# A change to a kernel

A Trainium2 kernel in Tile. Each change is traced through the code before it is run; then its result is given, and at the end why.

## The inputs

From the reference program:

~~~python
D_MODEL = 1024
BATCH = 1
SEQ = 1024
DEPTH = 1
RET_HEADS = 4
RET_DK = 256
RET_DV = 512
RET_CHUNK = 128
RET_QK_W = RET_HEADS * RET_DK
RET_V_W = RET_HEADS * RET_DV
ATT_GROUPS = ((128, 1), (512, 4), (2048, 16))
N_ATT_GROUPS = len(ATT_GROUPS)
ATT_HEADS_PER_GROUP = 4
ATT_HEAD_DIM = 128
ATT_GROUP_W = ATT_HEADS_PER_GROUP * ATT_HEAD_DIM
N_ATT_HEADS = N_ATT_GROUPS * ATT_HEADS_PER_GROUP
REL_BUCKETS = 32
REL_MAX_DIST = 2048
D_FF = 4 * D_MODEL
N_BRANCHES = 2
RMS_EPS = 1e-6
GN_EPS = 1e-5
ROPE_BASE = 10000.0
IN_SIZES = ([RET_QK_W, RET_QK_W, RET_V_W, RET_V_W]
            + [ATT_GROUP_W] * (3 * N_ATT_GROUPS)
            + [D_MODEL] * N_BRANCHES)
IN_COLS = sum(IN_SIZES)
IN_OFFSETS = [sum(IN_SIZES[:i + 1]) for i in range(len(IN_SIZES) - 1)]
kernel_name = "hybrid_retention_dilated_attn_block"
_drawn_inputs = setup_inputs
def setup_inputs(seed: int = 0) -> dict:
    key = jax.random.key(seed)
    ks = jax.random.split(key, 18)
    nrm = jax.random.normal
    f32 = jnp.float32
    return {
        "x": nrm(ks[0], (BATCH, SEQ, D_MODEL), f32),
        "c": nrm(ks[1], (BATCH, D_MODEL), f32),
        "w_ada": nrm(ks[2], (DEPTH, D_MODEL, 6 * D_MODEL), f32) * D_MODEL ** -0.5,
        "b_ada": nrm(ks[3], (DEPTH, 6 * D_MODEL), f32) * 0.02,
        "norm1_g": 1.0 + 0.02 * nrm(ks[4], (DEPTH, D_MODEL), f32),
        "w_in": nrm(ks[5], (DEPTH, D_MODEL, IN_COLS), f32) * D_MODEL ** -0.5,
        "rel_bias": nrm(ks[6], (REL_BUCKETS, N_ATT_HEADS), f32) * 0.5,
        "ret_gn_g": 1.0 + 0.02 * nrm(ks[7], (DEPTH, RET_V_W), f32),
        "ret_gn_b": 0.02 * nrm(ks[8], (DEPTH, RET_V_W), f32),
        "w_ret_out": nrm(ks[9], (DEPTH, RET_V_W, D_MODEL), f32) * RET_V_W ** -0.5,
        "w_att_out": nrm(ks[10], (DEPTH, ATT_GROUP_W, D_MODEL), f32) * ATT_GROUP_W ** -0.5,
        "w_o": nrm(ks[11], (DEPTH, D_MODEL, D_MODEL), f32) * D_MODEL ** -0.5,
        "norm2_g": 1.0 + 0.02 * nrm(ks[12], (DEPTH, D_MODEL), f32),
        "w_ff1": nrm(ks[13], (DEPTH, D_MODEL, D_FF), f32) * D_MODEL ** -0.5,
        "w_ff2": nrm(ks[14], (DEPTH, D_FF, D_MODEL), f32) * D_FF ** -0.5,
        "norm_f_g": 1.0 + 0.02 * nrm(ks[15], (D_MODEL,), f32),
    }
def setup_inputs(seed=0):
    import zlib
    import numpy as np
    out = dict(_drawn_inputs(seed))
    spreads = {}
    factors = {'norm1_g': 5.291,
     'ret_gn_g': 21.418,
     'ret_gn_b': 21.525,
     'norm2_g': 13.749,
     'norm_f_g': 21.063,
     'rel_bias': 14.762}
    for name, (base, spread) in spreads.items():
        noise = np.random.default_rng([zlib.crc32(name.encode()), seed]).standard_normal(out[name].shape)
        drawn = base * np.exp(spread * noise) if base else spread * noise
        out[name] = __import__('jax').numpy.asarray(drawn.astype(out[name].dtype))
    for name, factor in factors.items():
        out[name] = (out[name] * factor).astype(out[name].dtype)
    return out
~~~

## The kernel

This version passes the check below. Parts that the changes do not touch are left out, as marked.

~~~python
import itertools
import math
from contextlib import ExitStack
import numpy as np
import concourse.bass as bass
import concourse.tile as tile
from concourse import mybir
from concourse._compat import with_exitstack
F32 = mybir.dt.float32
F32R = mybir.dt.float32r
AF = mybir.ActivationFunctionType
ALU = mybir.AluOpType
AX = mybir.AxisListType
P = 128
# ... lines 15 to 44 left out
class Steps:
# ... lines 46 to 49 left out
    def mark(self):
        self.marks.append(sum(len(loads) for loads, _, _ in self.steps))
    def add(self, body, loads=(), manual=False):
        self.steps.append((list(loads), body, manual))
    def run(self, pre):
# ... lines 55 to 70 left out
        def prepare(s, room, only=False):
# ... lines 72 to 74 left out
            while len(results[s]) < len(loads):
# ... lines 76 to 80 left out
                elif only:
# ... lines 82 to 84 left out
                results[s].append(prep(raws.pop(state["used"])))
# ... lines 86 to 102 left out
                        room -= weights_of(t)
                        if len(results[t]) < len(self.steps[t][0]):
                            break
                body(*args)
@with_exitstack
def block_kernel(ctx, tc, io, stop=None, dbg=None):
    nc = tc.nc
    ctx.enter_context(tc.manual_schedule())
    def fv(t):
        return t.bitcast(F32)
    dram = ctx.enter_context(tc.tile_pool(name="dram", bufs=1, space=bass.MemoryType.DRAM))
    cst = ctx.enter_context(tc.tile_pool(name="cst", bufs=1))
    wraw = ctx.enter_context(tc.tile_pool(name="wraw", bufs=3))
    whl = ctx.enter_context(tc.tile_pool(name="whl", bufs=3))
    PS = {}
    def banks(single):
        if PS:
            PS["ctx"].close()
        PS["i"] = PS.get("i", 0) + 1
        PS["ctx"] = ExitStack()
        PS["p"] = PS["ctx"].enter_context(tc.tile_pool(name=f"psum{PS['i']}", bufs=2, space=bass.MemoryType.PSUM,
                                                       reuse_waits="tile"))
        PS["n"] = 8 if single else 4
    banks(True)
    def ps_mm(name):
        return PS["p"].tile([P, 2, 512], F32, tag="mm", bufs=2, name=name)
    def ps_s(name, shape=(P, 512)):
        return PS["p"].tile(list(shape), F32, tag="s", bufs=PS["n"], name=name)
    vec = cst.tile([P, VC_W], F32, name="vec")
    ct = cst.tile([P, CS_W], F32, name="ct")
    mods = cst.tile([P, 48], F32, name="mods")
    a1 = cst.tile([P, NK], F32, name="a1")
    a2 = cst.tile([P, NK], F32, name="a2")
    dsh = cst.tile([P, NK // 2], F32, name="dsh")
    pad = cst.tile([P, 2 * NK], F32, name="ng2")
    ng2 = pad[:, :NK]
    gnt = cst.tile([P, 64], F32, name="gnt")
    gnv = gnt[:, :32], gnt[:, 32:]
    ident = ct[:, CS_ID:CS_ID + P]
    ones = ct[:, CS_ONE:CS_ONE + 1]
    mhalf = ct[:, CS_MH:CS_MH + 8]
    SH1, SC1, G1, SH2, SC2, G2 = (8 * i for i in range(6))
    steps = Steps(nc, wraw, 3)
    def split_w(raw):
        hi = whl.tile([P, 1024], F32R, tag="wh", name=raw.name + "h")
        lo = whl.tile([P, 1024], F32R, tag="wl", name=raw.name + "l")
        nc.scalar.copy(hi, raw)
        nc.vector.tensor_sub(lo, raw, fv(hi))
        return hi, lo
    split_w.weight = True
    def mm3(outs, w, xs, first, last, skip=False):
        wh, wl = w
        for o, (xh, xl) in zip(outs, xs):
            nc.tensor.matmul(o, wl, xh, start=first, stop=False, skip_group_check=skip)
        for o, (xh, xl) in zip(outs, xs):
            nc.tensor.matmul(o, wh, xl, start=False, stop=False, skip_group_check=skip)
        for o, (xh, xl) in zip(outs, xs):
            nc.tensor.matmul(o, wh, xh, start=False, stop=last, skip_group_check=skip)
    def wk(w, k):
        return w[0][:, k * P:(k + 1) * P], w[1][:, k * P:(k + 1) * P]
    ORDER = ("11", "s1", "s3", "s2", "12", "22", "s4")
    OPERAND = {"11": "11", "12": "21", "s1": "t1", "s2": "t2", "s3": "t3", "22": "t4", "s4": "22"}
    BANK = {"11": 0, "12": 0, "s1": 1, "s4": 1, "s2": 2, "s3": 3, "22": 3}
    class Blocks:
        def __init__(self, name, operands, slots, kept, place, sums, temps, out):
# ... lines 168 to 174 stand in the diff
                b21, b22 = self.raw[q, 2][:, :512], self.raw[q, 2][:, 512:]
                if self.low and self.low[:2] == (q, {"s2": "s1", "s4": "s2"}.get(n)):
                    self.flush()
                if n[0] == "s":
                    if n == "s1":
                        self.s[q] = self.sums(f"{self.name}s{q}")
                    src = self.s[q][:, int(n == "s3")]
                    x, y = {"s1": (b21, b22), "s2": (src, b11), "s3": (b21, b11), "s4": (src, b12)}[n]
                    nc.vector.tensor_add(src, x, y)
                else:
                    src = {"11": b11, "12": b12, "22": b22}[n]
                kind = self.slots.pop(0)
                t = self.place(kind, f"{self.name}w{q}{n}")
                nc.scalar.copy(t[:, :512], src)
                self.flush()
                self.low = q, n, t, src
                self.w[q, n] = t, kind
        def flush(self):
            if self.low:
                _, _, t, src = self.low
                self.low = None
                nc.vector.tensor_sub(t[:, 512:], src, fv(t[:, :512]))
        def mm(self, q, n, ms=range(4)):
            if self.low and self.low[:2] == (q, n):
                self.flush()
            bank = BANK[n]
            ps = self.ps.setdefault(q, [None] * 4)
            if ps[bank] is None:
                ps[bank] = ps_s(f"{self.name}p{q}{bank}")
            t, kind = self.w[q, n]
            for m in ms:
                mm3([ps[bank]], (t[:, m * P:m * P + P], t[:, 512 + m * P:512 + m * P + P]), [self.x[OPERAND[n], m]],
                    m == 0 and n not in ("12", "s4", "22"), m == 3, True)
            if ms[-1] == 3 and self.kept(kind):
                self.slots.append(kind)
        def post(self, q, n):
            a, d, b, c = self.ps[q]
            if n == "11":
                self.t[q] = self.temps(f"{self.name}t{q}")
# ... lines 214 to 220 stand in the diff
            elif n == "12":
                self.out(q, "11", a)
            elif n == "22":
                self.out(q, "21", c, u)
            elif n == "s4":
                self.out(q, "12", u, d)
        def run(self, items, sums, before=lambda q, n: None, after=lambda q, n: None, ahead=()):
            items_ahead = lambda i: i + 1 < len(items) and items[i + 1][1] in ahead
            for i, (q, n) in enumerate(items):
                before(q, n)
                self.mm(q, n)
                if n in ahead:
                    self.post(q, n)
                while sums and len(self.slots) > 1:
# ... lines 235 to 241 stand in the diff
    right0 = r0.enter_context(tc.tile_pool(name="right0", bufs=1, side="right"))
    cb = right0.tile([P, 1024], F32, name="cb")
    hpool_ctx = ExitStack()
    hpool = hpool_ctx.enter_context(tc.tile_pool(name="hpool", bufs=1))
    hh = [hpool.tile([P, S], F32R, name=f"hh{k}") for k in range(NK)]
    hl = [hpool.tile([P, S], F32R, name=f"hl{k}") for k in range(NK)]
    def halves(h, l):
        return [(h[:, :512], l[:, :512]), (h[:, 512:], l[:, 512:])]
    hx = [halves(hh[k], hl[k]) for k in range(NK)]
    decay = right0.tile([P, H * C], F32, name="decay")
    cs = right0.tile([P, 2, S], F32, name="cossin")
    x_ctx = ExitStack()
    xpool = x_ctx.enter_context(tc.tile_pool(name="xpool", bufs=1, reuse_waits="tile"))
    def x4(name, dt=F32):
        return xpool.tile([P, 1024], dt, tag="x", bufs=26, name=name)
    xt = [x4(f"xt{k}") for k in range(NK)]
    rb1 = x4("rb1")
    onehot = [x4("onehot0"), x4("onehot1")]
    rows = [x4("rows"), onehot[1][:, 384:]]
    brow_d = [dram.tile([12, 384], F32, name=f"browd{g}") for g in range(3)]
    bias_d = [[dram.tile([P, 384], F32, name=f"biasd{g}_{a}") for a in range(4)] for g in range(3)]
    early = {}
    def early_load(k):
        for i in (SC1 + k, SH1 + k):
            early[i] = x4(f"em{i}")
            nc.sync.dma_start(early[i], io["w_ada"][i])
        nc.sync.dma_start(xt[k], io["xT"][k])
    def rstd_rows(acc, name, pool, meanwhile=None):
        nb = acc.shape[1] // P
        ss = ps_s(name + "ss")
        for b in range(nb):
            nc.tensor.matmul(ss[:, b:b + 1], acc[:, b * P:(b + 1) * P], ones, start=True, stop=True)
        if meanwhile:
            meanwhile()
        return rstd_of(ss[:, :nb], name, pool)
    def rstd_of(ss, name, pool):
        nb = ss.shape[1]
        rs = pool.tile([P, 8], F32, tag="rs", bufs=2, name=name + "rs")
        nc.vector.tensor_scalar(rs[:, :nb], ss, 1.0 / D, RMS_EPS, op0=ALU.mult, op1=ALU.add)
        nc.gpsimd.tensor_tensor(rs[:, :nb], rs[:, :nb], mhalf[:, :nb], op=ALU.pow)
        return rs
    def rstd_bcast(rs, b0, nb, name):
        rb = ps_s(name + "rb")
        for b in range(nb):
            nc.tensor.matmul(rb[:, b * P:(b + 1) * P], rs[:, b0 + b:b0 + b + 1].to_broadcast([P, P]),
                             ident, start=True, stop=True)
        return rb[:, :nb * P]
    bs1 = xpool.tile([P, NK], F32, name="bs1")
    rel = xpool.tile([P, 12], F32, name="rel")
    dsh1 = xpool.tile([P, NK // 2], F32, name="dsh1")
    ss1 = xpool.tile([P, NK], F32, name="ss1")
    first = {"lows": []}
    def bias_cut(t, g):
        return t[0][:, 384 * g:384 * g + 384] if g < 2 else t[1][:, :384]
    def startup(issue, prepare, limits):
        limits = iter(limits)
        first["release"] = lambda: issue(next(limits))
        crow, orow = x4("crow")[:1], x4("orow")[:1, :P]
        nc.vector.memset(rel[32:33], 1.0)
        nc.vector.memset(orow, 1.0)
        nc.sync.dma_start(crow, io["c"])
        xn = [x4(f"xn{b}") for b in range(NC)]
        for b in range(NC):
            nc.sync.dma_start(xn[b], io["x"][b])
            if b == 1:
# ... lines 307 to 334 left out
        first["lows"].pop(0)()
        mod1(1, (SH1,))
    def bias_rows(g):
# ... lines 338 to 340 left out
        nc.scalar.copy(r, ps)
# ... lines 342 to 411 left out
        shape, dt, bufs = R_SMALL[n]
# ... lines 413 to 416 left out
    yt_d = {n: dram.tile([P, 8, 512], F32, name=f"y{n}") for n in ("t1", "t2", "t3", "t4")}
    YB = ("11", "12", "21", "22")
    WN = ("11", "12", "22", "s1", "s2", "s3", "s4")
    wv_d = {n: [dram.tile([P, 1024], F32, name=f"wrv{n}{j}") for j in range(4)] for n in WN}
    ws_d = {n: [dram.tile([P, 1024], F32, name=f"wro{n}{j}") for j in range(4)] for n in WN}
    WB = {"s1": 2, "s3": 2, "11": 0, "12": 1, "22": 3}
    copies = [(d, src, n, j) for d, src in ((wv_d, "w_rv"), (ws_d, "w_ret_out"))
              for ns in (("s1", "s3"), ("11",), ("12",), ("22",)) for j in range(4) for n in ns]
    def copy_block():
        if copies:
            d, src, n, j = copies.pop(0)
            nc.sync.dma_start(d[n][j], io[src][WB[n], j])
            if n == "s3":
                quarter_sums(d, io[src], j)
    def quarter_sums(d, src, j):
        s1, s2, s3, s4 = (d[f"s{i}"][j] for i in (1, 2, 3, 4))
        def add(out, x):
            nc.gpsimd.dma_start(out, x, accum_op=ALU.add, max_dma_last_dim=8192)
        add(s1, src[3, j])
        add(s3, src[0, j])
        nc.gpsimd.dma_start(s2, s1)
        add(s2, src[0, j])
        nc.gpsimd.dma_start(s4, s2)
        add(s4, src[1, j])
# ... lines 441 to 448 left out
    def result_sums():
# ... lines 450 to 452 left out
        dma_sum(yt_d["t2"], yt_d["t1"], b22)
        dma_sum(yt_d["t4"], yt_d["t2"], b21)
# ... lines 455 to 458 left out
    def fetch(i):
# ... lines 460 to 462 left out
        elif i == 0:
# ... lines 464 to 477 left out
    def jit_qk(i):
# ... lines 479 to 484 left out
        nc.scalar.copy(t[:, 0], src)
        nc.gpsimd.tensor_sub(t[:, 1], src, fv(t[:, 0]))
        hd["j", i] = t
    def s_kt(i):
# ... lines 489 to 503 left out
        nc.scalar.copy(sm, ps[:, :C])
        nc.vector.tensor_add(sm, sm, ps[:, C:2 * C])
        nc.vector.tensor_mul(sm, sm, decay[:, h * C:(h + 1) * C])
        nc.scalar.copy(smh, sm)
# ... lines 508 to 515 left out
    def on_T(h, c):
        po = ps_s(f"oT{h}{c}", (P, 4, P))
        on = hd["o", h, c]
        if c == 0:
            hd["on", h] = [etile(f"on{h}{e}") for e in range(4)]
        for e in range(4):
            nc.tensor.transpose(po[:, e, :], on[:, e * P:(e + 1) * P], ident)
        for e in range(4):
            nc.scalar.copy(hd["on", h][e][:, c * C:(c + 1) * C], po[:, e, :])
# ... lines 525 to 535 left out
    def chunk(h, c, ahead, w=None):
# ... lines 537 to 551 left out
        if c < NC - 1:
            kh, kl = hd["k", g]
            for i in range(2):
                kv = ps_s(f"kv{h}{c}{i}")
                mm3([kv], (kh[:, i, :], kl[:, i, :]), [(vh, vl)], True, True)
                kvs.append(kv)
# ... lines 558 to 565 left out
        ahead(2)
# ... lines 567 to 574 left out
        if c < NC - 1:
            for i in range(2):
                nc.scalar.copy(sh[:, i, :], st[:, i, :])
# ... lines 578 to 592 left out
        on = p.tile([P, DV], F32, tag="on", bufs=1, name=f"onm{h}{c}")
# ... lines 594 to 606 left out
    def av_k(g, k, w):
# ... lines 608 to 621 left out
        for c in range(NC) if k == NK - 1 else ():
# ... lines 623 to 625 left out
            nc.scalar.copy(o, av[g][c])
            nc.sync.dma_start(va_d[g][c * C:(c + 1) * C], o)
    def split_first(raw):
        hi = whl.tile([P, 1024], F32R, tag="wh", name=raw.name + "h")
        lo = whl.tile([P, 1024], F32R, tag="wl", name=raw.name + "l")
        nc.scalar.copy(hi, raw)
        first["lows"].append(lambda: nc.vector.tensor_sub(lo, raw, fv(hi)))
        return hi, lo
    split_first.weight = True
    def av_first(kk):
        def body(ahead, w):
            for k in (2 * kk, 2 * kk + 1):
                if k == 0:
                    for j, rb in enumerate(first["rb"]):
                        nc.scalar.copy(rb1[:, 512 * j:512 * j + 512], rb)
                if k % 2 == 0:
                    ahead(1)
                if k + 1 < NK:
                    h1_mods(k + 1)
                    h1_scale(k + 1)
                    if first["lows"]:
                        first["lows"].pop(0)()
# ... lines 648 to 650 left out
                    elif k + 2 < NK:
# ... lines 652 to 681 left out
    for m in range(4):
# ... lines 683 to 685 left out
        XA["t4", m] = hh[2 * m][:, 512:], hl[2 * m][:, 512:]
    def sums_of_h(name):
        low = None
        for m in range(4):
# ... lines 690 to 696 left out
            elif name == "t3":
                r = e1
                nc.vector.scalar_tensor_tensor(r, e1, dsh1[:, m:m + 1], o1, op0=ALU.add, op1=ALU.subtract)
            elif name == "t2":
# ... lines 701 to 705 left out
            if name != "t4":
                t = x4(f"xa{name}{m}", F32R)
                XA[name, m] = t[:, :512], t[:, 512:]
            if low:
                nc.vector.tensor_sub(low[0], low[1], fv(low[2]))
            hi, lo = XA[name, m]
            nc.scalar.copy(hi, r)
            low = lo, r, hi
        nc.vector.tensor_sub(low[0], low[1], fv(low[2]))
    AB = {}
    ABW = io["w_av"]
    def avb_tile(n, part, name):
        if n in (2, 4, 6) or n > 11:
            return x4(name, F32R)
        return whl.tile([P, 1024], F32R, tag="w" + part, name=name)
# ... lines 721 to 730 left out
    def avb_sum(j, n):
# ... lines 732 to 734 left out
        avb_add(pairs_of(AB["s", j]), {"s1": "22", "s2": "11", "s4": "12"}[n], j)
    ABSEQ = ("11", "12", "s1", "s2", "s3", "22", "s4")
    def avb_fetch(i, j):
        n = ABSEQ[i]
        raw = AB["w", i, j] = cs[:, j] if n == "s3" else x4(f"abr{n}{j}")
        nc.sync.dma_start(pairs_of(raw), avb_src("21" if n == "s3" else "22", j))
        if n == "s3":
            avb_add(pairs_of(raw), "11", j)
    def avb_split(m, j=None):
        n = m if j is None else 2 * m + j
        sign = 1.0 if j is None else float(VPLAN[ABSEQ[m]][1])
        if j is not None and ABSEQ[m] in ("s1", "s2", "s4"):
# ... lines 747 to 756 left out
        if j is not None and ABSEQ[m] in ("s1", "s2"):
            avb_sum(j, {"s1": "s2", "s2": "s4"}[ABSEQ[m]])
# ... lines 759 to 774 left out
    def avb_post(i, p):
# ... lines 776 to 780 left out
        if n in ("11", "s2"):
            nc.scalar.copy(r1, ps)
# ... lines 783 to 788 left out
        elif n == "s3":
            nc.vector.tensor_sub(r2, r2, ps)
        elif n == "22":
# ... lines 792 to 794 left out
        blk = {"12": "11", "s4": "12", "s3": "22", "22": "21"}[n]
        c = p + 4 * (int(blk[1]) - 1)
        nc.sync.dma_start(va_d[int(blk[0])][c * C:(c + 1) * C], r1 if n == "s4" else r2)
    def av_blocks(ahead):
# ... lines 799 to 801 left out
        work = {(0, 0): [lambda: avb_split(2), lambda: avb_split(3)],
                (0, 1): [lambda: sums_of_h("t1")], (0, 2): [lambda: avb_split(2, 0)],
                (0, 3): [lambda: sums_of_h("t3")], (1, 0): [lambda: avb_split(2, 1)],
                (2, 0): [lambda: sums_of_h("t2")],
# ... lines 806 to 809 left out
                (3, 2): [lambda: sums_of_h("t4"), tables],
# ... lines 811 to 816 left out
                (5, 2): [lambda: a_load(1, 1), lambda: a_load(1, 2), lambda: BA.prep((0, "s3"))],
                (5, 3): [lambda: BA.prep((0, "s2"))]}
# ... lines 819 to 829 left out
    NA = len(PAIRS)
    OA = {}
    def a_load(q, part):
# ... lines 833 to 835 left out
        if q == 0 or q % 2 == 0 and part == 2:
            r = x4(f"wa{q}{part}")
        else:
            r = wraw.tile([P, 1024], F32, tag="raw", name=f"wa{q}{part}")
        nc.sync.dma_start(r, src[2 * i + part - 1])
        BA.raw[q, part] = r
# ... lines 842 to 849 left out
    def a_out(q, n, x, y=None):
# ... lines 851 to 858 left out
        elif pair[0] == "a" and pair[1] == 2:
# ... lines 860 to 868 left out
        if n in ("12", "21"):
            if pair[0] == "g":
                dst = gate_d[GATES[2 * pair[1] + i]]
            elif pair[0] == "a":
# ... lines 873 to 891 left out
    def queries_keys(ahead):
# ... lines 893 to 895 left out
        sums = [(q, n) for q in range(NA) for n in ORDER][4:]
        while len(BA.slots) > 1:
            BA.prep(sums.pop(0))
        def before(q, n):
            if n == ORDER[0] and q + 2 < NA:
                for part in (1, 2):
                    a_load(q + 2, part)
        turns = []
        def after(q, n):
            if n in ("s1", "s2", "12"):
# ... lines 906 to 910 left out
            if n == ORDER[-1] and PAIRS[q][0] == "r":
                while turns:
                    drain(turns.pop())
                turns.append(rotate(q))
            if q == NA - 1 and n in ("12", "s4"):
                v_load(n == "s4")
# ... lines 917 to 919 left out
        BA.run([(q, n) for q in range(NA) for n in ORDER], sums, before, after)
        while turns:
            drain(turns.pop())
        values(ahead)
    VPLAN = {"11": ("11", 1, "a"), "12": ("21", 1, "b"), "s1": ("t1", 1, "c"), "s2": ("t2", -1, "a"),
             "s3": ("t3", -1, "a"), "22": ("t4", -1, "a"), "s4": ("22", 1, "c")}
    VSEQ = [(hp, n) for hp in range(2) for n in VPLAN]
    V = {"post": []}
    def v_place(i, part, j):
        name = f"vw{part}{i}{j}"
        return whl.tile([P, 1024], F32R, tag="w" + part, name=name) if i % 3 == 1 and i < 13 else x4(name, F32R)
# ... lines 931 to 935 left out
    def v_w(i, j):
# ... lines 937 to 939 left out
        V["low", i, j] = lo, hi, sign
    def v_low(i, j):
        lo, hi, sign = V.pop(("low", i, j))
# ... lines 943 to 956 left out
    def v_post(i, p):
# ... lines 958 to 962 left out
        if n in ("11", "s2"):
            nc.scalar.copy(r1, ps)
# ... lines 965 to 969 left out
        if n != "s4" and i > len(VSEQ) - 4:
            t = x4(f"vo{i}{p}", F32R).rearrange("p (a b) -> p a b", a=2)
        elif n != "s4":
# ... lines 973 to 976 left out
        else:
            src, dst = {"12": (r1, r1), "s3": (r2, r2), "s4": (r1, r2)}[n]
            (nc.vector.tensor_sub if n == "s3" else nc.vector.tensor_add)(dst, src, ps)
            nc.scalar.copy(t[:, 0], dst)
            nc.vector.tensor_sub(t[:, 1], dst, fv(t[:, 0]))
        blk = {"12": "11", "s4": "12", "s3": "22", "22": "21"}[n]
        nc.sync.dma_start(v_d[2 * hp + int(blk[0]) - 1][:, p + 4 * (int(blk[1]) - 1)], fv(t))
    def values(ahead):
# ... lines 985 to 987 left out
        for i, (hp, n) in enumerate(VSEQ):
            if i + 2 <= last:
                v_load(i + 2)
            for p in range(4):
                v_mm(i, p)
                if V["post"]:
                    v_post(*V["post"].pop())
                V["post"].append((i, p))
# ... lines 996 to 1007 left out
                if i == last - 1 and p == 3:
                    ahead(2)
# ... lines 1010 to 1013 left out
        v_post(*V["post"].pop())
# ... lines 1015 to 1021 left out
    steps.add(av_blocks, manual=True)
    steps.add(queries_keys, manual=True)
    later_mods = [G1 + k for k in range(NK)] + [SH2 + k for k in range(NK)] + \
                 [SC2 + k for k in range(NK)] + [G2 + k for k in range(NK)]
    for h in range(H):
        for c in range(NC):
            steps.add((lambda h, c: lambda ahead, *w: chunk(h, c, ahead, *w))(h, c),
# ... lines 1029 to 1099 left out
    def k_split(pair, g, a, ps):
        hi, lo = ring(f"kh{pair}{g}{a}"), ring(f"kl{pair}{g}{a}")
        src, h_, l_ = by_blocks(ps, g), shaped(hi, g), shaped(lo, g)
        nc.scalar.copy(h_, src)
        nc.vector.tensor_sub(l_, src, fv(h_))
        A["k", g, a] = (hi, lo)
    def scores_gen(pair, g, a):
# ... lines 1107 to 1110 left out
        for bank in SB[g]:
# ... lines 1112 to 1114 left out
            for blk in bank:
# ... lines 1116 to 1118 left out
                cols.append((col, n))
                col += n
            n = cols[0][1]
            if all(x[1] == n for x in cols):
# ... lines 1123 to 1125 left out
                elif g == 1:
# ... lines 1127 to 1137 left out
    def scores_end(pair, g, a):
# ... lines 1139 to 1142 left out
        elif g == 1:
# ... lines 1144 to 1154 left out
    def v_rows(pair, g, j):
# ... lines 1156 to 1158 left out
        elif g == 1:
# ... lines 1160 to 1171 left out
    def v_split(pair, g):
        for j in range(2):
            lo = A["l", g, j]
            hi = v_tile(pair, g, j, "vh")
            nc.scalar.copy(hi, fv(lo))
# ... lines 1177 to 1183 left out
    def natural(t, g, x):
        if g == 0:
            ap = [[x, P], [P * x, 8], [1, x]]
        elif g == 1:
# ... lines 1188 to 1235 left out
    PT = {
# ... lines 1237 to 1241 left out
    def pv_tr(pair, g, a, bank):
# ... lines 1243 to 1249 left out
        nc.scalar.copy(ph[:, :n], pt[:, :n])
        nc.vector.tensor_sub(pl[:, :n], pt[:, :n], fv(ph[:, :n]))
        return ph, pl
    def pv_mm(g, a, bank, pt, acc, seen):
        ph, pl = pt
        runs = []
        for i, (q, half, k) in enumerate(bank):
            if runs and runs[-1][2] == k and q == runs[-1][1] + runs[-1][3] and q % 4 != 0:
                runs[-1][3] += 1
            else:
                runs.append([i, q, k, 1])
# ... lines 1261 to 1270 left out
    def pv_end(pair, g, a, acc):
        f = flat(acc)
        sumt = A["P", 0, a][:, :1024]
        if g == 0:
            nc.scalar.copy(sumt, f)
# ... lines 1276 to 1279 left out
        if g == 2:
# ... lines 1281 to 1283 left out
            nc.scalar.copy(ah, sumt)
            nc.vector.tensor_sub(al, sumt, fv(ah))
            A["att", h] = (ah, al)
    def pv(pair, *groups):
        items = [(g, a, bank) for g in groups for a in range(2) for bank in PT[g]]
        accs = {}
        queue = []
        def mm(g, a, bank, pt):
            if (g, a) not in accs:
                accs[g, a] = (ps_mm(f"pv{pair}{g}{a}"), set())
            pv_mm(g, a, bank, pt, *accs[g, a])
            if bank is PT[g][-1]:
                pv_end(pair, g, a, accs[g, a][0])
                return True
            return False
        for item in items:
            if item[2] is PT[item[0]][0]:
                del A["scaled", item[0], item[1]]
            queue.append((*item, pv_tr(pair, *item)))
            yield item is items[2]
            if len(queue) == 3:
                yield mm(*queue.pop(0))
        for item in queue:
            yield mm(*item)
# ... lines 1308 to 1319 left out
    def att_step(pair, i):
        g, a = combos[i]
        def body(*args):
# ... lines 1323 to 1329 left out
            elif pair == 0:
# ... lines 1331 to 1350 left out
    def cover_step(pair, n):
        i = COVER[pair][n]
        def body(*args):
# ... lines 1354 to 1363 left out
            elif n == 1:
                drain(at(gen, 4, lambda: v_split(pair, 0)))
            elif n == 2:
# ... lines 1367 to 1389 left out
    G = {}
    gate_ctx = ExitStack()
    mh_ctx = ExitStack()
    def gate_step(w):
# ... lines 1394 to 1398 left out
        G["p"] = gate_ctx.enter_context(tc.tile_pool(name="gates", bufs=1, side="right", reuse_waits="tile"))
        t = G["p"].tile([P, S], F32, tag="g1", bufs=8, name="g11")
        nc.scalar.activation(t, flat(ps), AF.Sigmoid)
        G[1, 1] = t
# ... lines 1403 to 1406 left out
        G[b, j] = G["p"].tile([P, S], F32, tag=f"g{b}", bufs=8, name=f"g{b}{j}")
        nc.sync.dma_start(G[b, j], gate_d[8 * b + j])
    steps.add(gate_step, [wsplit(io["w_gate"][len(COVER[0] + COVER[1])])])
    def open_mh():
        hpool_ctx.close()
        G["mh"] = mh_ctx.enter_context(tc.tile_pool(name="mh", bufs=1, reuse_waits="tile"))
        nc.vector.scalar_tensor_tensor(a2, mods[:, SC2:SC2 + NK], 1.0, vec[:, VC_N2:VC_N2 + NK],
                                       op0=ALU.add, op1=ALU.mult)
        G["mp"] = mh_ctx.enter_context(tc.tile_pool(name="mp", bufs=1, reuse_waits="tile"))
        sh = mods[:, SH2:SH2 + NK].rearrange("p (m j) -> p m j", j=2)
        nc.vector.tensor_sub(dsh, sh[:, :, 0], sh[:, :, 1])
    def mh(name):
        return G["mh"].tile([P, 512], F32R, tag="mh", bufs=32, name=name)
# ... lines 1420 to 1446 left out
    RPLAN = {"11": ("11", -1, "a"), "s1": ("t1", 1, "c"), "s2": ("t2", 1, "a"), "s4": ("22", 1, "c"),
             "s3": ("t3", -1, "a"), "12": ("21", 1, "b"), "22": ("t4", -1, "a")}
    RSEQ = [(n, c) for n in RPLAN for c in range(2)]
    Q = {"ps": {}, "post": [], "last": [], "todo": []}
    def r_x_load(i):
# ... lines 1452 to 1454 left out
        for m in range(4):
            Q["x", i, m] = mh(f"rl{i}{m}")
            nc.sync.dma_start(fv(Q["x", i, m]), src[:, 4 * c + m])
    def r_x(i, j):
        for m in (2 * j, 2 * j + 1):
            lo, hi, sign = Q["x", i, m], mh(f"rh{i}{m}"), float(RPLAN[RSEQ[i][0]][1])
# ... lines 1461 to 1463 left out
    def r_low(*now):
        Q["last"].append(now)
# ... lines 1466 to 1484 left out
    def r_place(i, part, s):
        name = f"rw{part}{i}{s}"
        if i == 0:
            return G["p"].tile([P, 1024], F32R, tag="g0", bufs=8, name=name)
        if i % 3 == 1:
            return whl.tile([P, 1024], F32R, tag="w" + part, name=name)
        return A["r1"].tile([P, 1024], F32R, tag="att", bufs=8, name=name)
    def r_w(i, s):
        lo, hi = Q["w", i, s], r_place(i, "h", s)
        nc.scalar.copy(hi, fv(lo))
# ... lines 1495 to 1506 left out
    def r_post(n, p):
# ... lines 1508 to 1515 left out
        dst = {"11": e[:, :512], "12": e[:, :512], "s2": e[:, 512:], "s4": e[:, 512:]}.get(n)
        if n[0] == "s" and n in ("s1", "s3"):
            dst = o[:, 512:]
        if n in ("11", "s1", "s2"):
            nc.scalar.copy(dst, ps)
        else:
            (nc.vector.tensor_add if n == "12" else nc.vector.tensor_sub)(dst, dst, ps)
    def r_gate_load(blk):
        for j in range(2):
            t = G["mp"].tile([P, 2, 512], F32, tag="rl", bufs=2, name=f"ga{blk}{j}")
# ... lines 1526 to 1540 left out
    def r_split(blk, p):
# ... lines 1542 to 1546 left out
        else:
            hi, lo = mh(f"mh{i}{hf}"), mh(f"ml{i}{hf}")
        nc.scalar.copy(hi, m)
        nc.vector.tensor_sub(lo, m, fv(hi))
        G["m", i, hf] = hi, lo
    DONE = {"s4": "12", "s3": "22", "12": "11"}
    def ret_out(ahead):
# ... lines 1554 to 1556 left out
        for i, (n, c) in enumerate(RSEQ):
# ... lines 1558 to 1564 left out
            for p in range(4):
                r_mm(i, p)
                if Q["post"]:
                    r_post(*Q["post"].pop())
                if c == 1:
                    Q["post"].append((n, p))
                if p < 2 and i + 1 < len(RSEQ):
                    r_w(i + 1, p)
                elif p > 1 and i + 2 < len(RSEQ):
# ... lines 1574 to 1578 left out
                if i == len(RSEQ) - 1:
# ... lines 1580 to 1584 left out
                    if p == 1:
                        ahead(1)
# ... lines 1587 to 1594 left out
    steps.add(ret_out, manual=True)
# ... lines 1596 to 1599 left out
    def norm_acc(x, f, key, pool):
        n = x.shape[1]
        if f == 0:
            acc = pool.tile([P, 512], F32, tag="nacc", bufs=2, name=f"acc{key}")[:, :n]
            nc.scalar.activation(acc, x, AF.Square)
            G["acc", key] = acc
        else:
            sq = pool.tile([P, 512], F32, tag="nsq", bufs=2, name=f"sq{key}{f}")[:, :n]
            nc.scalar.activation(sq, x, AF.Square)
            (nc.vector if f == 7 else nc.gpsimd).tensor_add(G["acc", key], G["acc", key], sq)
    def wo_step(hf, f):
        def body(w):
# ... lines 1612 to 1614 left out
            if hf == 0 and 0 < f < 5:
                w1_load((f - 1) % 2, 1 + (f - 1) // 2)
            if (hf, f) in EARLY:
                BF.prep(*EARLY[hf, f])
            if hf == 1 and f in (5, 6):
                w1_load(2, f - 4)
            hs = slice(512 * hf, 512 * hf + 512)
            ps = ps_s(f"wo{hf}{f}")
            ks = (0, 2, 4, 6, 1, 3, 5, 7)
            for k in ks:
                mm3([ps], wk(w, k), [G["m", k, hf]], k == 0, k == 7)
            if hf == 1 and f == 0:
                G["rs"] = rstd_rows(G["acc", "n20"], "n20", G["mp"])
            if hf == 1 and f == 1:
                G["rb"] = rstd_bcast(G["rs"], 0, 4, "n20")
            if hf == 1 and 1 < f < 7:
                h2_first(((0, 1), (2,), (3, 4), (5,), (6, 7))[f - 2])
            x = G["x1", f][:, hs]
            nc.vector.scalar_tensor_tensor(x, ps, mods[:, G1 + f:G1 + f + 1], x, op0=ALU.mult, op1=ALU.add)
            nc.sync.dma_start(x1_d[f][:, hs], x)
            norm_acc(x, f, f"n2{hf}", G["mp"])
        return body
    x1_d = [dram.tile([P, S], F32, name=f"x1d{f}") for f in range(8)]
    X = {}
    EARLY = {(0, 4): ((0, "11"), (1, "11")), (0, 5): ((0, "12"), (1, "12")), (0, 6): ((0, "s1"), (0, "s3")),
             (0, 7): ((1, "s1"), (1, "s3")), (1, 0): ((0, "s2"), (0, "s4")), (1, 1): ((1, "s2"), (1, "s4")),
             (1, 6): ((0, "22"),), (1, 7): ((1, "22"),)}
    def h2_first(ks):
        def low():
            k, t, lo, hi = G.pop("h2low")
            nc.vector.scalar_tensor_tensor(lo, t, mods[:, SH2 + k:SH2 + k + 1], fv(hi), op0=ALU.add, op1=ALU.subtract)
        for k in ks:
            t = G["x1", k][:, :512]
            nc.vector.scalar_tensor_tensor(t, t, a2[:, k:k + 1], G["rb"], op0=ALU.mult, op1=ALU.mult)
            hi, lo = mh(f"h2h{k}"), mh(f"h2l{k}")
            nc.scalar.activation(hi, t, AF.Identity, bias=mods[:, SH2 + k:SH2 + k + 1])
            X[("11", "21")[k % 2], k // 2] = (hi, lo)
            if "h2low" in G:
                low()
            G["h2low"] = (k, t, lo, hi)
        if ks[-1] == NK - 1:
            low()
    for hf in range(2):
        for f in range(8):
            steps.add(wo_step(hf, f), [wsplit(io["w_o"][f])])
    steps.mark()
    M = {}
    NQ = DFF // 256
    NS = 3
    a_d = {t: dram.tile([P, S], F32, name=f"ad{t}") for t in range(8 * NS, 2 * NQ)}
    xs_d = [dram.tile([P, 7, 4, 512], F32, name=f"xsd{c}") for c in range(NS)]
    def w1_load(q, part):
        if q < 2:
            t = G["p"].tile([P, 1024], F32, tag="g1", bufs=8, name=f"w1r{q}{part}")
        elif q < 3:
            t = wraw.tile([P, 1024], F32, tag="raw", name=f"w1r{q}{part}")
        else:
            t = G["p"].tile([P, 1024], F32, tag="g0", bufs=8, name=f"w1r{q}{part}")
        nc.sync.dma_start(t, io["w_ff1"][2 * q + part - 1])
        BF.raw[q, part] = t
    def f_place(kind, name):
        if kind[:3] == "att":
            return A["r1"].tile([P, 1024], F32R, tag="att", bufs=8, name=name)
        if kind == "g1":
            return G["p"].tile([P, 1024], F32R, tag="g1", bufs=8, name=name)
        return whl.tile([P, 1024], F32R, tag=kind, name=name)
# ... lines 1681 to 1687 stand in the diff
        i, t = int(n[0]) - 1, int(n[1]) - 1
        o = M["out", q][i][:, 512 * t:512 * t + 512]
        if y is None:
            nc.scalar.activation(o, x, AF.Relu)
        else:
            (nc.vector.tensor_add if n == "12" else nc.vector.tensor_sub)(o, x, y)
            nc.scalar.activation(o, o, AF.Relu)
        nc.scalar.activation(o, o, AF.Square)
        if n in ("12", "21"):
            r = M["out", q][i]
            if q >= 4 * NS:
                nc.sync.dma_start(a_d[2 * q + i], r)
            elif i == 0:
                nc.sync.dma_start(xs_d[q // 4][:, 0, q % 4], r[:, :512])
            else:
                nc.sync.dma_start(xs_d[q // 4][:, 1:3, q % 4], r.rearrange("p (t x) -> p t x", t=2))
    def a_sums(q, part):
        e, o = M["out", q]
        r = A["r1"].tile([P, 2, 512], F32, tag="att", bufs=8, name=f"as{q}{part}")
        if part == 0:
            nc.vector.tensor_sub(r[:, 0], e[:, :512], e[:, 512:])
            nc.vector.scalar_tensor_tensor(r[:, 1], r[:, 0], -1.0, o[:, 512:], op0=ALU.mult, op1=ALU.subtract)
            M["t2", q] = r[:, 1]
        else:
            nc.vector.tensor_sub(r[:, 0], o[:, 512:], e[:, 512:])
            nc.vector.scalar_tensor_tensor(r[:, 1], M.pop(("t2", q)), -1.0, o[:, :512], op0=ALU.mult,
                                           op1=ALU.subtract)
        nc.sync.dma_start(xs_d[q // 4][:, 3 + 2 * part:5 + 2 * part, q % 4], r)
    BF = Blocks("f", X, ["g1"] * 4 + ["att*"] * 4 + ["att"] * 2 + ["att*"] * 2 + ["wh", "wl"] * 3,
                lambda kind: kind in ("att", "wh", "wl"), f_place, f_sums, f_temps, f_out)
    def x_split(name, m, src, pool, tag, bufs, k=None):
        if tag == "mh":
            hi, lo = mh(f"x{name}{m}h"), mh(f"x{name}{m}l")
        else:
            t = pool.tile([P, 1024], F32R, tag=tag, bufs=bufs, name=f"x{name}{m}")
            hi, lo = t[:, :512], t[:, 512:]
        X[name, m] = hi, lo
        if k is None:
            nc.scalar.copy(hi, src)
            return lambda: nc.vector.tensor_sub(lo, src, fv(hi))
        sh = mods[:, SH2 + k:SH2 + k + 1]
        nc.scalar.activation(hi, src, AF.Identity, bias=sh)
        return lambda: nc.vector.scalar_tensor_tensor(lo, src, sh, fv(hi), op0=ALU.add, op1=ALU.subtract)
    def ff1(ahead):
        def t_(k, half):
            return G["x1", k][:, 512 * half:512 * half + 512]
        def norm(k):
            t = t_(k, 1)
            nc.vector.scalar_tensor_tensor(t, t, a2[:, k:k + 1], G["rb"], op0=ALU.mult, op1=ALU.mult)
        BF.mm(0, "11", range(3))
        G["rs"] = rstd_rows(G["acc", "n21"], "n21", G["mp"], lambda: BF.prep((2, "11"), (2, "s1")))
        BF.mm(0, "11", range(3, 4))
        BF.post(0, "11")
        BF.mm(1, "11", range(2))
        G["rb"] = rstd_bcast(G["rs"], 0, 4, "n21")
        BF.mm(1, "11", range(2, 4))
        BF.post(1, "11")
        BF.prep((2, "s3"))
        BF.mm(0, "12")
        BF.mm(1, "12")
        low = None
        for m in range(4):
            norm(2 * m)
            t1 = t_(2 * m, 0)
            nc.vector.tensor_sub(t1, t1, t_(2 * m, 1))
            if low:
                low()
            low = x_split("t1", m, t1, None, "mh", 32)
        norm(1)
# ... lines 1757 to 1820 stand in the diff
                a_sums(*late[q, n])
            if q == NQ - 2 and n in ("12", "22"):
                b_raw(0, "11", int(n == "22"))
            if q == NQ - 1:
                second_ahead(n)
        BF.run(items, sums[3:], before, after, ("s2",))
        x1_load(6, x1_d)
        x1_load(7, x1_d)
        b_x(1, 0)
        b_x(1, 1)
    PLAN = {"11": (0, "a", "11", 1), "s1": (3, "c", "22", -1), "s2": (4, "a", "12", 1), "s4": (2, "c", "12", 1),
            "s3": (5, "a", "22", -1), "12": (1, "b", "11", 1), "22": (6, "a", "21", -1)}
    SEQ = [(c, n) for c in range(NS) for n in PLAN]
    RAWS = [dict(zip(("11", "21", "22", "12"), t)) for t in
            (("raw raw", "raw rl", "rl wh", "wl wh"), ("wl wl", "wh raw", "raw raw", "rl rl"),
             ("wh wh", "wl wl", "wl wh", "rl rl"))]
    B = {"low": [], "ps": {}, "post": []}
    def b_tiles(name):
        return (G["p"].tile([P, S], F32R, tag="g1", bufs=8, name=name + "h"),
                A["r1"].tile([P, S], F32R, tag="att", bufs=8, name=name + "l"))
    def b_raw(c, b, s):
        tag = RAWS[c][b].split()[s]
        pool = {"raw": wraw, "rl": G["mp"]}.get(tag, whl)
        t = pool.tile([P, 1024], F32, tag=tag, bufs=2 if tag == "rl" else 3, name=f"w2r{c}{b}{s}")
        nc.sync.dma_start(t, io["w_ff2s"][(4 * c + ("11", "12", "21", "22").index(b)) * 2 + s])
        B[c, b, s] = t
    def b_flush():
        if B["low"]:
            lo, src, hi = B["low"].pop()
            nc.vector.tensor_sub(lo, src, fv(hi))
    def b_split(hi, lo, src):
        nc.scalar.copy(hi, src)
        b_flush()
        B["low"].append((lo, src, hi))
    def b_load(i):
        for j in range(2):
            if i < len(SEQ):
                c, n = SEQ[i]
                src = xs_d[c][:, PLAN[n][0], 2 * j:2 * j + 2].rearrange("p m x -> p (m x)")
            else:
                src = a_d[8 * NS + 2 * (i - len(SEQ)) + j]
            lo = A["r1"].tile([P, S], F32R, tag="att", bufs=8, name=f"b{i}{j}l")
            nc.sync.dma_start(fv(lo), src)
            B["x", i, j] = lo
    def b_x(i, j):
        lo = B["x", i, j]
        hi = G["p"].tile([P, S], F32R, tag="g1", bufs=8, name=f"b{i}{j}h")
        b_split(hi, lo, fv(lo))
        if i < len(SEQ):
            B["x", i, j] = [(hi[:, 512 * m:512 * m + 512], lo[:, 512 * m:512 * m + 512]) for m in range(2)]
        else:
            M["a", 8 * NS + 2 * (i - len(SEQ)) + j] = hi, lo
    def b_w(i, p):
        c, n = SEQ[i]
        b11, b12, b21, b22 = (B[c, b, p // 2][:, 512 * (p % 2):512 * (p % 2) + 512] if (c, b, p // 2) in B else None
                              for b in ("11", "12", "21", "22"))
        if n == "s1":
            B["s", p] = G["mh"].tile([P, 512], F32, tag="mh", bufs=32, name=f"w2s{c}{p}")
        if n == "s3":
            src = b21
            nc.vector.tensor_add(src, b21, b11)
        elif n[0] == "s":
            src = B["s", p]
            nc.vector.tensor_add(src, *{"s1": (b21, b22), "s2": (src, b11), "s4": (src, b12)}[n])
        else:
            src = {"11": b11, "12": b12, "22": b22}[n]
        hi, lo = mh(f"w2h{i}{p}"), mh(f"w2l{i}{p}")
# ... lines 1888 to 1904 left out
    def second_ahead(n):
# ... lines 1906 to 1909 left out
        elif n == "s1":
# ... lines 1911 to 1914 left out
        elif n == "s3":
# ... lines 1916 to 1918 left out
        elif n == "12":
            for p in range(4):
                b_w(1, p)
        elif n == "22":
            b_load(1)
    def ff2_blocks(ahead):
        for i, (c, n) in enumerate(SEQ):
# ... lines 1926 to 1931 left out
            if c + 1 < NS:
                for b in {"s3": ("11", "21"), "12": ("12",), "22": ("22",)}.get(n, ()):
# ... lines 1934 to 1937 left out
            for p in range(4):
# ... lines 1939 to 1943 left out
                if B["post"]:
                    b_post(*B["post"].pop())
                B["post"].append((i, p))
                if i == len(SEQ) - 1 and p == 1:
                    b_flush()
                    ahead(1)
        b_flush()
        b_post(*B["post"].pop())
    def a_prep(t):
        def prep(raw):
            hi, lo = b_tiles(f"a{t}")
            nc.scalar.copy(hi, raw)
# ... lines 1956 to 1971 left out
    def last_prep(j):
        def prep(raw):
            for f in range(2):
                src = raw[:, 512 * f:512 * f + 512]
                hi, lo = mh(f"wlh{j}{f}"), mh(f"wll{j}{f}")
                nc.scalar.copy(hi, src)
# ... lines 1978 to 1980 left out
    def ff2_last(r, j):
        t0, n = RUNS[r]
        hs = slice(t0, t0 + n)
        def body():
            for i in (2 * j, 2 * j + 1):
# ... lines 1986 to 1991 left out
                norm_acc(x, i, f"nf{r}", G["mp"])
# ... lines 1993 to 2009 left out
    def fin_rows(r):
        G["rs", r] = rstd_rows(G["acc", f"nf{r}"], f"nf{r}", G["mp"])
# ... lines 2012 to 2024 left out
    def staging(r, i):
        n = RUNS[r][1]
        if n == 512:
            t = G["mp"].tile([P, 1024], F32, tag="rl", bufs=2, name=f"out{r}{i}")
        else:
            t = G["mh"].tile([P, 512], F32, tag="mh", bufs=32, name=f"out{r}{i}")
        return t.rearrange("p (f t) -> p f t", f=2)
    nff = DFF // P
    steps.add(ff1, manual=True)
    steps.add(ff2_blocks, manual=True)
# ... lines 2035 to 2142 left out
def kernel(**inputs):
# ... lines 2144 to 2148 left out
    for name, a in packed.items():
# ... lines 2150 to 2157 left out
~~~

## The check

Each version is built for the chip and then run in the instruction-level simulator with its race detector on. The run must end, and the outputs must be finite and agree with the reference within bounds. A version can fail by a data race, a semaphore race, a deadlock, NaN or inf, wrong values, a read of memory that it has not written, or a refusal by the build. The simulator fills memory that was never written with NaN and refuses most reads of bytes that still belong to an earlier tile. Tile gives a tile its slot at its first write; tiles of one tag take their slots in the order in which the code first writes them, while other ready work may be reordered; a deadlock over slots is found when the kernel is built. The race detector takes semaphore waits and drains, with what follows from them, as order. Queue order serves between TensorE's matmuls and transposes, except in the row-tile case below; on another engine it does not order a compute instruction's write after an earlier compute instruction's read, whatever the distance. It also counts as data races, when nothing orders them, two engines on one PSUM bank and 32-partition quadrant, reads included; two matmuls from different row tiles of one tiling mode into one bank and quadrant; and two Pool instructions in which different Q7 cores both read or both write the same 16 partitions, the cores being counted from each operand's start partition. A wait on an engine's compute instruction covers its earlier compute instructions. Most reads of SBUF or PSUM bytes last written under another tensor's name are refused, padding included.

## Change 1, to the kernel above

~~~diff
--- before.py
+++ after.py
@@ -168,7 +168,7 @@
             self.name, self.x, self.slots, self.kept = name, operands, slots, kept
             self.place, self.sums, self.temps, self.out = place, sums, temps, out
             self.raw, self.w, self.ps, self.t, self.s = {}, {}, {}, {}, {}
-            self.low = None
+            self.low, self.held = None, set()
         def prep(self, *items):
             for q, n in items:
                 b11, b12 = self.raw[q, 1][:, :512], self.raw[q, 1][:, 512:]
@@ -214,7 +214,14 @@
                 nc.scalar.copy(self.t[q][0], a)
                 return
             u, v = self.t[q]
-            if n == "s2":
+            if n == "s1":
+                nc.scalar.copy(v, d)
+                self.held.add(q)
+            elif n == "s2" and q in self.held:
+                nc.vector.tensor_sub(u, u, b)
+                nc.vector.tensor_add(v, v, u)
+                self.out(q, "22", c, v)
+            elif n == "s2":
                 nc.vector.tensor_sub(u, u, b)
                 nc.vector.tensor_sub(v, c, u)
                 self.out(q, "22", v, d)
@@ -235,7 +242,7 @@
                     self.prep(sums.pop(0))
                 if not items_ahead(i):
                     self.flush()
-                if n not in ahead:
+                if n not in ahead and n != "s1":
                     self.post(q, n)
                 after(q, n)
     r0 = ExitStack()
@@ -1681,7 +1688,8 @@
     def f_sums(name):
         return G["mp"].tile([P, 2, 512], F32, tag="rl", bufs=2, name=name)
     def f_temps(name):
-        return [G["mp"].tile([P, 512], F32, tag=t, bufs=2, name=name + t) for t in ("nsq", "h2t")]
+        tags = ("nacc", "nacc") if name == "ft2" else ("nsq", "h2t")
+        return [G["mp"].tile([P, 512], F32, tag=t, bufs=2, name=name + t) for t in tags]
     def f_out(q, n, x, y=None):
         if ("out", q) not in M:
             M["out", q] = [G["p"].tile([P, S], F32, tag="g0", bufs=8, name=f"a{2 * q + i}") for i in range(2)]
@@ -1757,64 +1765,69 @@
         low()
         BF.mm(0, "s1")
         BF.mm(1, "s1")
-        lows = []
         for m in range(4):
             if m > 0:
                 norm(2 * m + 1)
-            lows.append(x_split("22", m, t_(2 * m + 1, 1), None, "mh", 32, 2 * m + 1))
+                low()
+            low = x_split("22", m, t_(2 * m + 1, 1), None, "mh", 32, 2 * m + 1)
+            if m % 2 == 0:
+                BF.post(m // 2, "s1")
+        for m in range(4):
             t3 = t_(2 * m, 1)
             nc.vector.scalar_tensor_tensor(t3, t3, dsh[:, m:m + 1], t_(2 * m + 1, 1), op0=ALU.add, op1=ALU.subtract)
-            if m > 0:
-                low()
+            low()
+            if m == 0:
+                BF.mm(0, "s4")
+                BF.mm(1, "s4")
             low = x_split("t3", m, t3, G["p"], "g1", 8)
-        def t2(m):
+        for m in range(4):
             k = 2 * m + 1
             t = t_(k, 1)
-            lows[m]()
             nc.vector.scalar_tensor_tensor(t, t, mods[:, SH2 + k:SH2 + k + 1], t_(2 * m, 0), op0=ALU.add, op1=ALU.add)
-            return x_split("t2", m, t, G["p"], "g1", 8)
-        for m in range(4):
-            l = t2(m)
             low()
-            low = l
             if m == 0:
                 BF.mm(0, "s3")
                 BF.mm(1, "s3")
-        low()
-        BF.mm(0, "s2")
-        BF.mm(1, "s2")
+            low = x_split("t2", m, t, G["p"], "g1", 8)
         def t4(m):
             k = 2 * m + 1
             t = t_(k, 0)
             nc.vector.scalar_tensor_tensor(t, t, mods[:, SH2 + k:SH2 + k + 1], t_(k, 1), op0=ALU.add, op1=ALU.subtract)
             return x_split("t4", m, t, A["r1"], "att", 8)
-        low = t4(0)
+        l = t4(0)
+        low()
+        BF.mm(0, "s2")
+        BF.mm(1, "s2")
         BF.post(0, "s2")
+        l()
+        low = t4(1)
+        l = t4(2)
         low()
-        low = t4(1)
+        BF.post(0, "12")
         BF.post(1, "s2")
+        l()
+        low = t4(3)
+        BF.post(0, "s4")
         low()
-        low = t4(2)
-        l = t4(3)
-        low()
-        l()
+        BF.post(1, "12")
+        BF.post(1, "s4")
         for k in range(NK):
             del G["x1", k]
-        for q in (3, 4):
-            for part in (1, 2):
-                w1_load(q, part)
-        for q in range(2):
-            BF.post(q, "12")
+        for part in (1, 2):
+            w1_load(3, part)
         sums = [(q, n) for q in range(2, NQ) for n in ORDER]
-        items = [(q, n) for n in ("s4", "22") for q in range(2)] + sums
+        items = sums[:2] + [(0, "22"), (1, "22")] + sums[2:]
         def before(q, n):
+            if (q, n) == (2, "22"):
+                for part in (1, 2):
+                    w1_load(4, part)
             if q > 2 and n == ORDER[0] and q + 2 < NQ:
                 for part in (1, 2):
                     w1_load(q + 2, part)
             if q == NQ - 1 and n in ("s2", "12"):
                 for f in range(3):
                     x1_load(f + 3 * (n == "12"), x1_d)
-        late = {(0, "22"): (0, 0), (1, "22"): (1, 0), (2, "11"): (0, 1), (2, "12"): (1, 1)}
+        late = {(0, "22"): (0, 0), (1, "22"): (1, 0), (2, "s2"): (0, 1), (2, "12"): (1, 1)}
         late.update({(q + 1, n): (q, part) for q in range(2, 4 * NS) for part, n in enumerate(("11", "s1"))})
         def after(q, n):
             if (q, n) in late:
~~~

### Trace

1. The diff in order, without judgement.
   - `Blocks.__init__`: adds `self.held`, a Python set.
   - `Blocks.post`: a new "s1" branch (ScalarE copy of PSUM bank `d` into `v`) and a new "s2" branch for held q.
   - `Blocks.run`: no longer posts "s1". This class also serves `BA`.
   - `f_temps`: "ft2" takes two tiles of tag "nacc" in place of "nsq" and "h2t".
   - `ff1`: operands come in the order 22, t3, t2, t4. The s4 products precede s3 and s2, and posts 12 and s4 of q 0 and 1 are made by hand.
   - `w1_load(4)` moves to `before` of (2,"22"). `items` starts (2,11), (2,s1), (0,22), (1,22). `a_sums(0,1)` moves to (2,"s2").

2. Algebra of the held path. `a, d, b, c` are banks 0, 1, 2, 3. The old branch does u -= b, v = c - u, out 22 = v - d. The new one does v = d, u -= b, v += u, out 22 = `self.out(q, "22", c, v)`. For "22", `f_out` takes the `tensor_sub` arm, giving c - d - u, the same value. One operand is PSUM and one SBUF, so the limit of one PSUM tensor input per VectorE instruction, stated on the Trainium skill's PSUM page, holds.

3. Is `d` copied before s4 accumulates into it? `BANK` puts s1 and s4 in bank 1, and `n not in ("12", "s4", "22")` means s4 does not start a group. `BF.post(m // 2, "s1")` runs at m=0 for q=0 and at m=2 for q=1, in the first loop. Both `BF.mm(.., "s4")` calls are in the second loop, so Tile orders write after read. `self.t[q]` exists from `BF.post(0, "11")` and `BF.post(1, "11")`. At post s2, bank 3 holds only s3, since (0,22) comes in `run`.

4. Does `run` lose a needed post? For q >= 2 and for `BA`, the old chain shows no arm for "s1", and `held` stays without them. `post(2, "s2")` takes the old arm with `d` = s1 alone, because (2,s4) comes last. Closed.

5. In-place sums, with E0, E1, O0, O1 for the halves of x1[2m] and x1[2m+1].
   - First loop: the low of 22_0 runs at m=1, of 22_1 at m=2, of 22_2 at m=3. 22_3 is pending and runs in the second loop at m=0, before `BF.mm(0, "s4")`.
   - Second loop: E1 = E1 + dsh - O1, with O1 not yet overwritten. t3_0 to t3_2 get lows at m=1 to 3.
   - Third loop, m=0: O1 becomes t2, reading E0 (t1). All 22 lows that read O1 are already issued. `low()` here is t3_3, ahead of `BF.mm(0, "s3")`.
   - `l = t4(0)`, then `low()` is t2_3, ahead of `BF.mm(0, "s2")`.
   - Then `l()` is t4_0, `low()` t4_1, `l()` t4_2, and the last `low()` t4_3. All precede the 22 products in `run`.
   No low is skipped or called twice, and each operand is complete before its product.

6. Output order. `f_out` sends `r[:, :512]` when n is "12", so block 11 must exist by then. Block 11 comes from post 12 and block 12 from post s4: `BF.post(0, "12")` precedes `BF.post(0, "s4")`, and likewise for q=1. Both s4 posts need u after s2: `BF.post(0, "s2")` and `BF.post(1, "s2")` come first. Block 21 comes from post 22 in `run`, after 22 was written. `a_sums(0, 0)` at (0,22) reads 11, 12 and 22, all present.

7. PSUM slots, taking the 8 single banks. First writes: p00, ss, p10, rb, p01, p11, p03, p13, p02, p12. The ninth and tenth need ss and rb. ss ends before rb, and rb ends with norm(7) in the first loop. When (2,11) wants p20, posts 12, s2 and s4 have released banks 0, 2 and 1 of both q. No cycle.

8. Temps. Is "ft2" needed before ft0 is free? (2,11) posts before (0,22), which still reads u0, so the nsq pair would be full; nacc serves. Its two slots held n20 (read at wo (1,0)) and n21 (read in `rstd_rows` at the start of `ff1`). u of ft2 is first written at post (2,11), v at post (2,s2). ft3 reuses nsq and h2t after the q=0 posts. Later "nf" accumulators come after ft2's last read at (2,s4). Shapes agree at [P,512].
   Both tiles are named "ft2nacc". Is a repeated name refused? The Trainium skill does not say. The passing code names `cst` tile "a2" and also `f_out`'s q=1 tile "a2" while `norm` still needs the former, so a repeated name on live tiles already builds; a repeat within one tag is not shown.

9. Weight slots. The initial list has 18. EARLY takes 14, and (2,11) wh, (2,s1) wl, (2,s3) wh leave [wl]. mm (0,s4) and (0,s2) each return att, so `run` starts with [wl, att, att]. Trips:
   - (2,11) returns wh; prepped: (2,s2) wl, (2,12) att, (2,22) att.
   - (2,s1): (2,s4) wh. (0,22): (3,11) wl; `w1_load(3)` is already done.
   - (1,22): (3,s1). (2,s3): (3,s3). (2,s2): (3,s2). (2,12): (3,12).
   - (2,22): (3,22). (2,s4): (3,s4). (3,11): (4,11).
   `w1_load(4)` at `before` (2,22) precedes the first read of raw[4]. For q=3, raw[5] is loaded at (3,11), ahead of its use at (4,11).

10. Tag "att", 8 slots. Eight EARLY weights fill it. t4(0) needs one: s1, s4 and s3 products for both q have freed six by code order, enough for all four t4 tiles. These stay. Next (2,12), (2,22), as00, as10 fill the rest. as01, at (2,s2), is a ninth while as00 waits for it through `M["t2", 0]`. Does that lock? The slot can come from the (2,12) weight after its product. That product needs weight (2,12), whose low is flushed by the (2,22) prep, and post (2,11), a ScalarE copy; both are earlier in code. No DVE work after as01 feeds it, so the wait closes without a cycle. At (2,11), the old place, the forward wait spanned more products.

11. Tag "g0", 8 slots: out0 and out1 (4), w1r3 (2), out2 at (2,s2) and (2,12) (2). w1r4 needs out0's two, released by as01 and the earlier stores. as01 depends only on mm (2,12), which precedes (2,22). On the sync queue its store is ahead of the w1r4 loads. w1r5 then takes out1's slots after as11. Closes.

12. Tag "g1": four EARLY weights and four raws of q 0 and 1. Products 11 and 12 are done, and the last low, (1,22), is flushed by the (2,11) prep. t3 then t2 take eight, in code order.

13. Forecast: no fault was found. The riskiest access is the s4 product onto bank 1 while s1 must survive for block 22; `nc.scalar.copy(v, d)`, issued for both q before the first s4, closes it. What remains open is the repeated name and the slot wait of step 10, whose edges are acyclic. The version is expected to pass.

Verdict before the run: it passes the check (chance of passing: 85 in 100).

### Result

The version passed the check. It also gave the right result on a Trainium2 chip.

## Why change 1 passed

A near version deadlocked:

~~~text
DeadlockException: Deadlock detected!
Tile ft2nsq_13300 (needed by I-13302, InstTensorCopy from kernel.py::214) is waiting for a slot of tag 'nsq' of pool 'mp' (bufs=2); all of that tag's slots are held by ft0nsq_12998, ft1nsq_13019.
If the tiles on a line above must be live at the same time, raise bufs= for their tag or give some of them another tag.
  line 2163, in kernel: with tile.TileContext(nc) as tc:
~~~

From that version to this one:

~~~diff
--- before.py
+++ after.py
@@ -1689,5 +1689,6 @@
         return G["mp"].tile([P, 2, 512], F32, tag="rl", bufs=2, name=name)
     def f_temps(name):
-        return [G["mp"].tile([P, 512], F32, tag=t, bufs=2, name=name + t) for t in ("nsq", "h2t")]
+        tags = ("nacc", "nacc") if name == "ft2" else ("nsq", "h2t")
+        return [G["mp"].tile([P, 512], F32, tag=t, bufs=2, name=name + t) for t in tags]
     def f_out(q, n, x, y=None):
         if ("out", q) not in M:
@@ -1772,13 +1773,12 @@
             if m % 2 == 0:
                 BF.post(m // 2, "s1")
-        for q in range(2):
-            BF.mm(q, "s4")
         for m in range(4):
             t3 = t_(2 * m, 1)
             nc.vector.scalar_tensor_tensor(t3, t3, dsh[:, m:m + 1], t_(2 * m + 1, 1), op0=ALU.add, op1=ALU.subtract)
             low()
+            if m == 0:
+                BF.mm(0, "s4")
+                BF.mm(1, "s4")
             low = x_split("t3", m, t3, G["p"], "g1", 8)
-        for q in range(2):
-            BF.mm(q, "s3")
         for m in range(4):
             k = 2 * m + 1
@@ -1786,7 +1786,8 @@
             nc.vector.scalar_tensor_tensor(t, t, mods[:, SH2 + k:SH2 + k + 1], t_(2 * m, 0), op0=ALU.add, op1=ALU.add)
             low()
+            if m == 0:
+                BF.mm(0, "s3")
+                BF.mm(1, "s3")
             low = x_split("t2", m, t, G["p"], "g1", 8)
-        for q in range(2):
-            BF.mm(q, "s2")
         def t4(m):
             k = 2 * m + 1
@@ -1796,4 +1797,6 @@
         l = t4(0)
         low()
+        BF.mm(0, "s2")
+        BF.mm(1, "s2")
         BF.post(0, "s2")
         l()
~~~

The easiest place to break was the slot of the temporaries of q = 2. This change makes `items` start with `sums[:2] + [(0, "22"), (1, "22")]`, so (2,"11") is posted before (0,"22") and (1,"22"). `post(2, "11")` makes `self.t[2]` and writes its first tile with `nc.scalar.copy(self.t[q][0], a)`. The first tiles of q = 0 and 1 are still live there, because `self.out(q, "21", c, u)` reads `u` at "22".

The near version took tags `("nsq", "h2t")` for every q. Its message says that `ft2nsq` waits for tag `nsq`, bufs=2, with both slots held by `ft0nsq` and `ft1nsq`; the waiting instruction is an InstTensorCopy. The code shows why neither is released first: under `tc.manual_schedule()` both reads of `u` stand on VectorE behind the low of weight (2,"s4"), which waits for a ScalarE copy that stands behind the blocked post of (2,"11").

The passing line is `tags = ("nacc", "nacc") if name == "ft2" else ("nsq", "h2t")`. Tag "nacc" has two slots. Their accumulators, n20 and n21, have last been read in `rstd_rows`, the second one early in `ff1`, so both slots are free. By `post(3, "11")` the posts of (0,"22") and (1,"22") are over, so ft3 can use "nsq" again. The deciding rule, that a tile waits for a slot of its tag until an earlier tile is released, is Tile's and is shown by the message.

The other lines that differ do not bear on tag "nsq". They mend an order that the message does not report: the near version issued the products s4, s3 and s2 before the pending `low()` of the last 22, t3 and t2 operand, and the passing version issues each `low()` first, as step 5 of the trace found.

The trace in hindsight. The forecast was right. Step 8 decided it: it asked whether "ft2" is needed before ft0 is free, found the "nsq" pair full at (2,"11") and closed it with "nacc". That is the deadlock the near version reported.

Step 8 is false in one clause: "while `norm` still needs the former". The last `norm` call, norm(7), is in the first loop, before the first `f_out` of q = 1 at `BF.post(1, "s2")`. The inference drawn from it, that a repeated name on live tiles already builds, loses its support.

The pass settles the doubt over two tiles named `ft2nacc`, which the build accepts, and the forward wait of step 10. The recounts of steps 7, 9, 10 and 11 (10 bank tiles, 18 slots with 14 early, 8 "att", 8 "g0") agree with the code.

To carry over. When a later block's first product is moved ahead of an earlier block's last post, count the live temporaries of each tag at the new first write against its bufs. If another tag is borrowed, check that its earlier tiles have had their last read by then.
